# A change to a kernel

A Trainium2 kernel in raw Bass. Each change is traced through the code before it is run; then its result is given, and at the end why.

## The inputs

From the reference program:

~~~python
D_MODEL = 1024
BATCH = 1
SEQ = 256
DEPTH = 2
CTX_LEN = 256
GRID_W = 64
CONV_DIM = 512
CONV_K = 31
NA_HEADS = 8
HEAD_DIM = 64
NA_DIM = NA_HEADS * HEAD_DIM
NA_KH_MAX = 8
NA_KW = 16
ROPE_THETA = 10000.0
FFN_DIM = 2816
FFN_CONV_K = 3
N_BRANCH = 2
EPS = 1e-6
GLU_END = 2 * CONV_DIM
QKV_END = GLU_END + 3 * NA_DIM
IN_DIM = QKV_END + N_BRANCH * D_MODEL
N_META = 16
A_HEAD_DIM = 64
A_W = D_MODEL // 2
A_HEADS = A_W // A_HEAD_DIM
IDX_HEADS = 8
IDX_DIM = 64
TOPK_MAX = 256
B_HEAD_DIM = 64
B_HALF = B_HEAD_DIM // 2
B_W = D_MODEL // 4
B_HEADS = B_W // B_HEAD_DIM
C_HEAD_DIM = 64
C_W = D_MODEL // 4
C_HEADS = C_W // C_HEAD_DIM
RET_CHUNK = 128
ROPE_BASE = 10000.0
REL_BUCKETS = 32
REL_MAX_DIST = 128
D_FF = 4 * D_MODEL
Q_BLOCK = 128
IN_SIZES = (A_W, A_W, A_W, IDX_HEADS * IDX_DIM, IDX_DIM, IDX_HEADS, B_W, B_W, B_W, C_W, C_W, C_W, C_W)
IN_COLS = sum(IN_SIZES)
_first_inputs = second_inputs
_narrow_inputs = second_inputs
_drawn_inputs = setup_inputs
def setup_inputs(seed=0):
    out = dict(first_inputs(seed))
    for name, value in second_inputs(seed + 1).items():
        if name != "x":
            out[name + "_2"] = value
    return out
def setup_inputs(seed=0):
    import zlib
    import numpy as np
    out = dict(_drawn_inputs(seed))
    spreads = {}
    factors = {'na_rpb': 4.416, 'diff_lambda_2': 3.727}
    for name, (base, spread) in spreads.items():
        noise = np.random.default_rng([zlib.crc32(name.encode()), seed]).standard_normal(out[name].shape)
        drawn = base * np.exp(spread * noise) if base else spread * noise
        out[name] = jnp.asarray(drawn.astype(out[name].dtype))
    for name, factor in factors.items():
        out[name] = (out[name] * factor).astype(out[name].dtype)
    return out
~~~

## The kernel

This version passes the check below. Parts that the changes do not touch are left out, as marked.

~~~python
import math
from contextlib import ExitStack
import concourse.bass as bass
import numpy as np
from concourse import mybir
F32 = mybir.dt.float32
F32R = mybir.dt.float32r
ALU = mybir.AluOpType
ACT = mybir.ActivationFunctionType
AXX = mybir.AxisListType.X
P = 128
D = 1024
DC = D // P
SEQ = 256
CTX = 256
DEPTH = 2
# ... lines 17 to 19 left out
GRID_W = 64
CONV_C = 512 // P
TAPS = 31
HALO = TAPS // 2
HEADS = 8
HD = 64
QC = HEADS * HD // P
FF_C = 2816 // P
RPB_PAD = 128
T_BOTH = SEQ + CTX
# ... lines 30 to 38 left out
S1, S2, S0 = 0, N1, N1 + N2
S_ALL = N1 + N2 + N0
VLEN = 544
SLAB = 8 * P
# ... lines 43 to 51 stand in the diff
L2_FRONT = 23
L2_SLABS = L2_FRONT + 8 + DC + FF2_C + FF2_C
N_SLABS = DEPTH * (L1_SLABS + L2_SLABS)
# ... lines 55 to 64 left out
    PRM2[_name] = (_n, _n + _w)
    _n += _w
PRM2_N = _n
# ... lines 68 to 74 stand in the diff
    _n += _w
TAB_N = _n
def lambda_init(layer):
    return 0.8 - 0.6 * math.exp(-0.3 * layer)
def build(nc, A, out, marks):
# ... lines 80 to 88 left out
    def sem(name):
        if name not in sems:
            sems[name] = ctx.enter_context(nc.semaphore(name))
            counts[name] = 0
        return sems[name]
    def done(name, key, by=1):
        s = sem(GROUP.get(name, name))
        counts[GROUP.get(name, name)] += by
        assert (name, key) not in seen, (name, key)
        seen[name, key] = counts[GROUP.get(name, name)]
        return s, by
    def again(name, n):
        counts[name] += n
    def after(name, key, plus=0):
        at_ = SAME.get(name, name)
        return sem(GROUP.get(at_, at_)), marks.get((name, key), 1) + plus
    with ctx:
        top = [16512]
        def at(name, shape, dt, offset):
            t = nc.alloc_sbuf_tensor_at(name, [P, *shape], dt, offset=offset)
            return t[(slice(None),) * (len(shape) + 1)]
        def sb(name, shape, dt=F32):
            n = int(np.prod(shape)) * 4
            t = at(name, shape, dt, top[0])
            top[0] += -(-n // 32) * 32
            assert top[0] <= nc.sbuf_usable_end, name
            return t
        bank = [ctx.enter_context(nc.psum_tensor(f"bank{i}", [P, 512], F32)) for i in range(8)]
        lin, aux = bank[0:4], bank[4:8]
# ... lines 118 to 124 stand in the diff
        cvec = sb("cvec", [DC, 2])
        cth = sb("cth", [DC, 2])
        mod = sb("mod", [DEPTH, 6 * DC, 2])
        a1 = sb("a1", [DEPTH, DC, 2])
        a2 = sb("a2", [DEPTH, DC, 2])
# ... lines 130 to 138 left out
        rinv = at("rinv", [512], F32, work + 10240)
# ... lines 140 to 149 left out
        ada_part = at("ada_part", [2, 512], F32, work + 4096)
# ... lines 151 to 155 left out
        X = sb("X", [DC, T_BOTH])
        h_at = top[0]
        h_hi = sb("h_hi", [DC, T_BOTH], F32R)
        h_lo = sb("h_lo", [DC, T_BOTH], F32R)
        y_hi = at("y_hi", [DC, T_BOTH], F32R, h_at)
# ... lines 161 to 167 stand in the diff
        q_at = top[0]
        qT = sb("qT", [QC, T_BOTH])
        kT = sb("kT", [QC, T_BOTH])
        at_hi = at("at_hi", [QC, T_BOTH], F32R, q_at)
        at_lo = at("at_lo", [QC, T_BOTH], F32R, q_at + QC * T_BOTH * 4)
        V = sb("V", [4, 512])
        up_at = top[0]
        upad = sb("upad", [CONV_C, 2, SEQ + 2 * HALO])
# ... lines 176 to 180 left out
        cs = at("cs", [DC, 32], F32, top[0] - 2 * 256 * 4)
        tab1 = sb("tab1", [2 * SEQ + GRID_W])
        end1 = top[0]
        cos1, sin1, win = tab1[:, 0:SEQ], tab1[:, SEQ:2 * SEQ], tab1[:, 2 * SEQ:2 * SEQ + GRID_W]
# ... lines 185 to 213 left out
        KI, QI, QCR, KCR, QB, KB, QA, KA, GC = 0, 1, 5, 7, 9, 11, 13, 17, 21
# ... lines 215 to 217 left out
        oneh = at("oneh", [2, VLEN], F32, cv_at + VLEN * 4)
        relb = at("relb", [A_HEADS + B_HEADS], F32, cv_at + 3 * VLEN * 4)
# ... lines 220 to 226 stand in the diff
            a, b = PRM1[name]
            if c is None:
                return prm[:, layer, a:b]
            return prm[:, layer, a + c:a + c + 1] if type(plus) is int else prm[:, layer, bass.ds(a + c + plus, 1)]
# ... lines 231 to 239 left out
        def streams(ap, layer, lo=0, hi=SEQ):
# ... lines 241 to 244 left out
        def parts(layer):
            return [(s, slice(s * SEQ, (s + 1) * SEQ)) for s in range(2 if layer == 0 else 1)]
# ... lines 247 to 257 left out
        UNITS = [("c", h, 0) for h in range(C_HEADS)] + [("b", h, c) for h in range(B_HEADS) for c in range(2)]
# ... lines 259 to 294 left out
        def cols2(layer, key=False):
            return slice(META if layer and not key else 0, T2)
        def is_key(c):
            return c in (KI, KCR, KCR + 1, KB, KB + 1) or KA <= c < GC
        def has_values(t):
            return UNITS[t][0::2] != ("b", 0)
# ... lines 301 to 306 stand in the diff
            def load(i, it=None):
                plus = 0 if it is None else it * 8
                if i >= RING:
                    sp.wait_ge(sem("w_lo_ready"), i - RING + 1 + plus)
# ... lines 311 to 330 stand in the diff
                    load(start + b, it)
            for i in range(start + reps * 8, N_SLABS):
                load(i)
            for c in range(DC):
                sp.wait_ge(*after("out_ready", c))
# ... lines 336 to 343 stand in the diff
        def _(pool):
            def rest(q, it=None):
                plus = 0 if it is None else it * 8
                pool.wait_ge(sem("w_hi_ready"), q + 1 + plus)
                s = q % RING
                for p in range(LO_PIECES):
                    part = slice(p * SLAB // LO_PIECES, (p + 1) * SLAB // LO_PIECES)
                    i = pool.tensor_tensor(w_lo[:, s, part], raw[:, s, part], w_hi[:, s, part].bitcast(F32), ALU.subtract)
                i.then_inc(sem("w_lo_ready"), 1)
# ... lines 353 to 359 left out
        def _(act):
            nxt = [0]
            def round_weights(q, it=None):
                i, s = q, q % RING
                a, n = landed(i)
                act.wait_ge(a, n + (0 if it is None else it * (8 // RING) * 16))
                if q >= RING:
                    act.wait_ge(sem("slab_used"), q - RING + 1 + (0 if it is None else it * 8))
                act.activation(w_hi[:, s, :], raw[:, s, :], ACT.Copy).then_inc(sem("w_hi_ready"), 1)
# ... lines 369 to 372 left out
            def copy(dst, src, **kw):
                return act.activation(dst, src, ACT.Copy, **kw)
            tb = A["tables"]
            act.dma_start(cst[:, :], tb[:, TAB["ident"][0]:TAB["sel"][1]]).then_inc(*done("const_in", 0, 16))
            act.dma_start(cvec[:, :, :], A["cvec"]).then_inc(*done("const_in", 1, 16))
            act.dma_start(X[:, :, :], A["x_in"]).then_inc(*done("x_in", 0, 16))
            act.dma_start(prm[:, :, :], A["prm1"]).then_inc(*done("prm_in", 0, 16))
# ... lines 380 to 397 stand in the diff
                        off = ((layer * HEADS + h) * 7 + 3 - (2 * t + r)) * GRID_W * RPB_PAD + GRID_W - 1
                        src = bass.AP(by_offset.tensor, off, [[RPB_PAD - 1, GRID_W], [GRID_W * RPB_PAD, 4], [1, GRID_W]])
                        act.dma_start(biash[r * GRID_W:(r + 1) * GRID_W, h % 2, t, :]
                                      .rearrange("p (a b) -> p a b", a=4), src)\
# ... lines 402 to 404 left out
            def norm(tag, X_, T, k_ready, summed=True, slab=None):
                for c in range(DC):
                    if slab is not None:
                        ahead(slab + c)
                    if k_ready:
                        act.wait_ge(*after(*k_ready(c)))
                    if c >= (2 if summed else 3):
                        act.wait_ge(*after("norm_summed" if summed else "norm_added", (tag, c - 2)))
                    dst = rinv[:, 0:T] if not summed and c == 0 else sq[:, c % 2, 0:T]
                    act.activation(dst, X_[:, c, 0:T], ACT.Square).then_inc(*done("norm_sq", (tag, c)))
                if slab is not None:
                    ahead(slab + DC)
                act.wait_ge(*after("norm_summed", (tag, DC - 1)))
                root(rinv[:, 0:T], aux[0][:, 0:T], "norm_root", tag)
            def norm_round(tag, hi, shift, streams_):
                for c in range(DC):
                    act.wait_ge(*after("normed", (tag, c)))
                    for st, cols in streams_:
# ... lines 423 to 426 left out
                        i.then_inc(*(done("norm_hi", (tag, c)) if st == streams_[-1][0] else done("norm_hi_part", (tag, c, st))))
# ... lines 428 to 433 left out
            def network1(layer):
                T = n_tok(layer)
                first_slab = first["l1", layer]
                def shift(row):
                    return lambda c, st: mod[:, layer, row + c, st:st + 1]
                if layer == 0:
                    act.wait_ge(*after("x_in", 0))
# ... lines 441 to 456 stand in the diff
                        act.wait_ge(*after("chunk", (layer, "gate", n)))
                        act.activation(gates[:, n, 0:T], lin[n % 2][:, 0:T], ACT.Tanh, scale=0.5)\
# ... lines 459 to 485 left out
                    elif kind == "V":
                        act.wait_ge(*after("attn_pv", (layer, n)))
                        r = slice((n % 2) * HD, (n % 2) * HD + HD)
                        copy(at_hi[r, n // 2, 0:T], aux[3][r, 0:T]).then_inc(*done("attn_hi", (layer, n)))
                    elif kind == "var":
                        ahead(s + 2 * DC)
                        for c in range(CONV_C):
                            act.wait_ge(*after("conv_centred", (layer, c)))
                            if c >= 2:
# ... lines 495 to 502 stand in the diff
                    act.wait_ge(*after("chunk", (layer, "glu_g", c)))
                    if c >= 2:
                        act.wait_ge(*after("glu_out", (layer, c - 2)))
                    act.activation(glu_t[:, c % 2, 0:T], lin[(2 * c) % 4][:, 0:T], ACT.Tanh, scale=0.5)\
                        .then_inc(*done("glu_tanh", (layer, c)))
# ... lines 508 to 511 left out
                for c in range(2 * QC):
                    ahead(s)
                    act.wait_ge(*after("chunk", (layer, "qk", c)))
# ... lines 515 to 521 left out
                act.wait_ge(*after(f"rpb_rows{layer}", HEADS - 1))
                load_bias(layer, 0)
                for q in range(QKV_V_SLABS):
                    ahead(s + q)
                    ada_here(GLU_SLABS + 2 * QC + q)
                attend("Sx", 0)
                for tt in range(4):
# ... lines 529 to 538 stand in the diff
                act.wait_ge(*after("ln_var", (layer, CONV_C - 1)))
                root(rinv[:, 0:T], aux[1][:, 0:T], "ln_root", layer)
                for c in range(CONV_C + 1):
# ... lines 542 to 544 left out
                    if c:
                        act.wait_ge(*after("conv_silu", (layer, c - 1)))
                        copy(cv_hi[:, c - 1, 0:T], nb[:, c - 1, 0:T]).then_inc(*done("conv_hi", (layer, c - 1)))
                for m in range(DC):
                    ahead(s)
                    act.wait_ge(*after("merged", (layer, m)))
                    copy(y_hi[:, m, 0:T], nr[:, m % 2, 0:T]).then_inc(*done("merge_hi", (layer, m)))
                    s += 1
                s += DC
                if layer == 0:
# ... lines 555 to 561 stand in the diff
                    plus = 0 if it is None else it * 4
                    act.wait_ge(sem("up_out"), base_up + j + 1 + plus)
                    dst = fa_hi[:, j, :] if it is None else fa_hi[:, bass.ds(j + plus, 1), :].rearrange("p a t -> p (a t)")
                    copy(dst, lin[(2 * b + 1) % 4][:, 0:SEQ]).then_inc(*done("up_hi", (layer, j)))
                def up(j, b, it=None):
                    plus = 0 if it is None else it * 4
                    for w, buf in enumerate((up_a, up_g)):
# ... lines 569 to 572 left out
                        act.wait_ge(sem("slab_used"), s + 2 * j + w + 1 + plus * 2)
                        if j >= 2 or it is not None:
                            act.wait_ge(sem("up_out"), base_up + j - 1 + plus)
# ... lines 576 to 582 left out
                    act.wait_ge(sem("up_conv"), 2 * (base_up + j + 1) + plus * 2)
# ... lines 584 to 587 left out
                def second_network_tables():
                    act.wait_ge(*after("vec_out", 0))
                    act.dma_start(H[:, :, 0:META], A["meta"]).then_inc(*done("meta_in", 0, 16))
                    act.dma_start(wi_r[:, :, :], A["wi"][0]).then_inc(*done("wi_in", 0, 16))
                    act.dma_start(lamp[:, :], A["lam"][0:1, :].to_broadcast((P, P))).then_inc(*done("lam_in", 0, 16))
# ... lines 593 to 595 left out
                def down(j, b, it=None):
                    plus = 0 if it is None else it * 8
                    if it is not None or j >= 2:
                        act.wait_ge(sem("slab_used"), s_down + j - 1 + plus)
                    src = ffa[:, j, 0:T] if it is None else ffa[:, bass.ds(j + plus, 1), 0:T].rearrange("p a t -> p (a t)")
# ... lines 601 to 604 left out
                    copy(dn_hi[:, j % 2, 0:T], src).then_inc(*done("down_hi", (layer, j)))
# ... lines 606 to 651 left out
            def network2(layer):
# ... lines 653 to 673 left out
                for step in L2_PLAN:
                    kind, k = step[0:2]
                    if kind == "slab":
# ... lines 677 to 683 left out
                        else:
                            scale = HD ** -0.5 if QA <= c < KA or KCR <= c < QB else 32 ** -0.5 if QB <= c < KB else 1.0
# ... lines 686 to 717 left out
                    elif kind == "V" and has_values(k):
                        name, h, _ = UNITS[k]
# ... lines 720 to 744 left out
                def ff1(j, b, it=None):
# ... lines 746 to 751 left out
                    if it is not None or j >= 2:
                        act.wait_ge(sem("ff1_sq"), base + j - 1 + plus)
# ... lines 754 to 756 left out
                def ff1_hi(j, b, it=None):
                    plus = 0 if it is None else it * 8
                    act.wait_ge(sem("ff1_sq"), base + j + 1 + plus)
                    cols = cols2(layer)
                    dst = f2_hi[:, j, cols] if it is None else f2_hi[:, bass.ds(j + plus, 1), cols].rearrange("p a t -> p (a t)")
                    copy(dst, lin[b % 4][:, cols]).then_inc(*done("ff1_hi", (layer, j)))
# ... lines 763 to 787 left out
        def _(pe):
            readers = {}
            def claim(b):
                if b in readers:
                    pe.wait_ge(*after(*readers.pop(b)))
            def weights(i, it=None):
                pe.wait_ge(sem("w_lo_ready"), i + 1 + (0 if it is None else it * 8))
            def three(o, i, k, a_hi, a_lo, start, stop, col=None):
                s = i % RING
                hi, lo = w_hi[:, s, k * P:(k + 1) * P], w_lo[:, s, k * P:(k + 1) * P]
# ... lines 798 to 800 left out
            def chunk(i, b, T, a_hi, a_lo, key, reader, h_key=None, t0=0):
                weights(i)
                claim(b)
                for k in range(DC):
                    if h_key:
                        pe.wait_ge(*after("norm_lo", (h_key, k)))
                    mm = three(bank[b][:, t0:T], i, k, a_hi[:, k, t0:T], a_lo[:, k, t0:T], k == 0, k == DC - 1)
# ... lines 808 to 822 stand in the diff
            def made(i, b, key, reader):
                seen["chunk", key] = seen["slab_used", i]
                readers[b] = reader
            def norm_sum(tag, T, summed=True):
                claim(4)
                if not summed:
                    pe.wait_ge(*after("norm_added", (tag, DC - 1)))
                    pe.matmul(aux[0][:, 0:T], ones_d, rinv[:, 0:T], start=True, stop=True)\
                        .then_inc(*done("norm_summed", (tag, DC - 1)))
                for c in range(DC if summed else 0):
                    pe.wait_ge(*after("norm_sq", (tag, c)))
# ... lines 834 to 883 stand in the diff
                    s += 2
                for c in range(2 * QC):
                    Tq = T if c < QC else T_BOTH
                    chunk(s, c % 4, Tq, h_hi, h_lo, (layer, "qk", c), ("qk_out", (layer, c)))
# ... lines 888 to 891 left out
                for q in range(QKV_V_SLABS):
# ... lines 893 to 906 left out
                    ada_here(GLU_SLABS + 2 * QC + q)
                    if q == 2:
                        scores_x(layer, 0)
                    s += 1
# ... lines 911 to 917 stand in the diff
                    elif kind == "Sx":
                        scores_x(layer, n)
# ... lines 920 to 940 left out
                def attention_branch(m):
                    weights(s + m)
                    claim(m % 4)
                    if m == 0:
                        pe.wait_ge(*after("attn_lo", (layer, HEADS - 1)))
# ... lines 946 to 1044 left out
            def rope(layer, c):
                claim(5)
                src = qT[:, c, 0:SEQ] if c < QC else kT[:, c - QC, 0:SEQ]
# ... lines 1048 to 1287 left out
            def values2(layer, t):
                name, h, _ = UNITS[t]
# ... lines 1290 to 1307 left out
        def _(dve):
            def tt(o, a, b, op):
                return dve.tensor_tensor(o, a, b, op)
# ... lines 1311 to 1316 left out
            def inverse(ap, root, name, key):
                dve.wait_ge(*after(root, key))
                dve.reciprocal(ap, ap).then_inc(*done(name, key))
                dve.wait_ge(*after(name, key))
            def norm_add(tag, c, T):
                dve.wait_ge(*after("norm_sq", (tag, c)))
# ... lines 1323 to 1330 stand in the diff
                        h = hi[:, c, cols].bitcast(F32)
                        if shift is None:
                            i = tt(lo[:, c, cols], nb[:, c % 4, cols], h, ALU.subtract)
                        else:
                            i = stt(lo[:, c, cols], nb[:, c % 4, cols], shift(c, st), h, ALU.add, ALU.subtract)
                        i.then_inc(*(done("norm_lo", (tag, c)) if st == streams_[-1][0] else done("norm_lo_part", (tag, c))))
                for c in range(DC):
                    if c >= 4:
                        dve.wait_ge(*after("norm_lo", (tag, c - 4)))
                    for st, cols in streams_:
                        i = stt(nb[:, c % 4, cols], X_[:, c, cols], scale(c, st), rinv[:, cols], ALU.mult, ALU.mult)
                        i.then_inc(*(done("normed", (tag, c)) if st == streams_[-1][0] else done("normed_part", (tag, c))))
                    if c >= 2:
                        rest(c - 2)
                rest(DC - 2)
                rest(DC - 1)
            dve.memset(eps[:, :], EPS).then_inc(*done("eps_set", 0))
            dve.memset(cs[:, :, :], 0.0).then_inc(*done("c_silu_part", 0))
            dve.wait_ge(*after("c_tanh", 0))
            dve.wait_ge(*after("c_silu_part", 0))
# ... lines 1351 to 1370 stand in the diff
                    ts(gh[:, layer, 0, :, :], mod[:, layer, 2 * DC:3 * DC, :], 0.5, ALU.mult).then_inc(*done("mod_part", (layer, 4)))
                    dve.tensor_copy(gh[:, layer, 1, :, :], mod[:, layer, 5 * DC:6 * DC, :]).then_inc(*done("mod_ready", layer))
            def half_parameters(layer):
                for n, (name, lo, hi) in enumerate((("dw", 0, CONV_C * TAPS), ("lng", 0, CONV_C), ("lnb", 0, CONV_C),
# ... lines 1375 to 1377 left out
                fdw = par(layer, "fdw").rearrange("p (t c) -> p t c", t=3)[:, :, FF_C:2 * FF_C]
                ts(fdw, fdw, 0.5, ALU.mult).then_inc(*done("prm_half", (layer, 4)))
            def network1(layer):
# ... lines 1381 to 1412 stand in the diff
                        n = 2 if layer == 0 else 1
                        src = upad[:, c, 0:n, t:t + SEQ]
                        w = par(layer, "dw", c * TAPS + t)
                        dst = streams(cv[:, c, :], layer)
                        if t == 0:
# ... lines 1418 to 1421 left out
                            ts(dst, src, w, ALU.mult, par(layer, "dwb", c), ALU.add).then_inc(*done("conv_tap", (layer, c, t)))
                        else:
                            dve.wait_ge(*after("conv_tap", (layer, c, t - 1)))
                            stt(dst, src, w, dst, ALU.mult, ALU.add).then_inc(*done("conv_tap", (layer, c, t)))
                    del taps[:count]
                def biased_max(h, units):
# ... lines 1428 to 1434 left out
                    for u in units:
                        dve.wait_ge(*after("attn_score", (layer, h, u if u < 2 else 3)))
                        if u < 2:
                            ps = bank[sx_bank(h, u)]
                            tt(ps[:, 0:SEQ], ps[:, 0:SEQ], bh[:, u, :], ALU.add).then_inc(*done("attn_added", (layer, h, u)))
# ... lines 1440 to 1460 left out
                for c in range(2 * QC):
                    ada_here(GLU_SLABS + c)
                    src = qT[:, c, 0:SEQ] if c < QC else kT[:, c - QC, 0:SEQ]
                    dve.wait_ge(*after("rope_turn", (layer, c)))
                    tt(nt[:, c % 2, 0:SEQ], aux[1][:, 0:SEQ], sin1, ALU.mult).then_inc(*done("rope_part", (layer, c)))
                    tt(src, src, cos1, ALU.mult).then_inc(*done("rope_cos", (layer, c)))
                    dve.wait_ge(*after("rope_cos", (layer, c)))
                    dve.wait_ge(*after("rope_part", (layer, c)))
                    tt(src, src, nt[:, c % 2, 0:SEQ], ALU.add).then_inc(*done("rope_out", (layer, c)))
                    if c < 2 * QC - 1:
                        tap(TAPS_QK)
                for q in range(QKV_V_SLABS):
                    ada_here(GLU_SLABS + 2 * QC + q)
                    if q < QKV_V_SLABS - 1:
                        tap(TAPS_V)
# ... lines 1476 to 1481 stand in the diff
                        biased_max(h, [0, 1])
                    elif kind == "Sc":
# ... lines 1484 to 1498 left out
                for c in range(CONV_C + 2):
                    if c < CONV_C:
# ... lines 1501 to 1504 left out
                        ts(v, v, par(layer, "lnb", c), ALU.add).then_inc(*done("conv_affine", (layer, c)))
                    if 1 <= c <= CONV_C:
                        v = nb[:, c - 1, 0:T]
                        dve.wait_ge(*after("conv_tanh", (layer, c - 1)))
                        stt(v, sq[:, (c - 1) % 2, 0:T], 1.0, v, ALU.add, ALU.mult).then_inc(*done("conv_silu", (layer, c - 1)))
# ... lines 1510 to 1517 left out
                for m in range(DC):
                    dve.wait_ge(*after("chunk", (layer, "branch", m)))
# ... lines 1520 to 1528 left out
                    tt(nr[:, m % 2, 0:T], nt[:, 0, 0:T], nt[:, 1, 0:T], ALU.add).then_inc(*done("merged", (layer, m)))
# ... lines 1530 to 1533 left out
                for m in range(DC):
                    dve.wait_ge(*after("chunk", (layer, "mix", m)))
# ... lines 1536 to 1575 left out
                def up_rest(j, b, it=None):
                    plus = 0 if it is None else it * 4
                    dve.wait_ge(sem("up_hi"), j + 1 + plus)
                    hi, lo = (x[:, j, :] if it is None else x[:, bass.ds(j + plus, 1), :].rearrange("p a t -> p (a t)")
                              for x in (fa_hi, fa_lo))
                    tt(lo, lin[(2 * b + 1) % 4][:, 0:T], hi.bitcast(F32), ALU.subtract).then_inc(*done("up_split", j))
                def down(j, b, it=None):
                    plus = 0 if it is None else it * 8
                    dve.wait_ge(sem("down_hi"), base + j + 1 + plus)
                    src = ffa[:, j, 0:T] if it is None else ffa[:, bass.ds(j + plus, 1), 0:T].rearrange("p a t -> p (a t)")
# ... lines 1586 to 1622 left out
            def rope2(layer, c):
                cols = cols2(layer, is_key(c))
                src = pj[:, c, cols]
# ... lines 1626 to 1631 left out
            def biased_max(layer, t):
                name, h, _ = UNITS[t]
# ... lines 1634 to 1678 left out
            def network2(layer):
# ... lines 1680 to 1714 left out
                for step in VECTOR_PLAN:
# ... lines 1716 to 1722 left out
                    elif kind == "index":
                        h = k
                        dve.wait_ge(*after("index_relu", (layer, h)))
                        for t, (lo, n) in enumerate(((S1, N1), (S2, N2))):
                            w = wis[:, 8 * t + h:8 * t + h + 1]
                            src = relu2[:, h % 2, lo:lo + n]
# ... lines 1729 to 1793 left out
                def ff1(j, b, it=None):
                    plus = 0 if it is None else it * 8
                    dve.wait_ge(sem("ff1_relu"), base + j + 1 + plus)
# ... lines 1797 to 1800 left out
                def ff1_rest(j, b, it=None):
                    plus = 0 if it is None else it * 8
                    dve.wait_ge(sem("ff1_hi"), base + j + 1 + plus)
                    cols = cols2(layer)
                    hi, lo = (x[:, j, cols] if it is None else x[:, bass.ds(j + plus, 1), cols].rearrange("p a t -> p (a t)")
                              for x in (f2_hi, f2_lo))
                    tt(lo, lin[b % 4][:, cols], hi.bitcast(F32), ALU.subtract).then_inc(*done("ff1_out", (layer, j)))
# ... lines 1808 to 1817 left out
                for m in range(DC):
                    dve.wait_ge(*(after("ff2_sum", (layer, m)) if m < DC - 1 else after("chunk", (layer, "ff2"))))
                    tt(H[:, m, cols2(layer)], bank[m][:, cols2(layer)], H[:, m, cols2(layer)], ALU.add).then_inc(*done("ff2_out", (layer, m)))
# ... lines 1821 to 1838 left out
def shape_tables():
# ... lines 1840 to 1848 left out
    for name, half in (("perm1", 16), ("perm2", 32)):
        m = np.zeros((P, P))
        for j in range(P):
# ... lines 1852 to 1861 stand in the diff
    inv = (f(10000.0) ** (-np.arange(0, 32, 2, dtype=f) / f(32))).astype(f)
    ang = np.zeros((P, SEQ), f)
# ... lines 1864 to 1898 left out
def weight_stream(w):
# ... lines 1900 to 1921 left out
    for l in range(DEPTH):
        m = w["w_in_2"][l]
        at = {"qa": 0, "ka": 512, "va": 1024, "qi": 1536, "ki": 2048, "qb": 2120, "kb": 2376, "vb": 2632,
              "qc": 2888, "kc": 3144, "vc": 3400, "gc": 3656}
# ... lines 1926 to 1937 left out
        for c in range(FF2_C):
            slabs.append(tiles(w["w_ff1_2"][l], c * P))
# ... lines 1940 to 1947 stand in the diff
    w = {k: np.asarray(v) for k, v in inputs.items()}
    prm1, prm2 = [], []
    for l in range(DEPTH):
        dw = by_feature(w["conv_dw"][l]).transpose(0, 2, 1).reshape(P, -1)
# ... lines 1952 to 1959 left out
    rpb = np.zeros((DEPTH, HEADS, 15, RPB_PAD), w["na_rpb"].dtype)
# ... lines 1961 to 1983 left out
    _, marks = emit({})
# ... lines 1985 to 1988 left out
~~~

## The check

Each version is built for the chip and then run in the instruction-level simulator with its race detector on. The run must end, and the outputs must be finite and agree with the reference within bounds. A version can fail by a data race, a semaphore race, a deadlock, NaN or inf, wrong values, a read of memory that it has not written, or a refusal by the build. The simulator fills memory that was never written with NaN and refuses most reads of bytes that still belong to an earlier tile.

## Change 1, to the kernel above

~~~diff
--- before.py
+++ after.py
@@ -43,9 +43,11 @@
 RING = 4
 LO_PIECES = 2
 ADA_RING = 8
+ADA_UNIT = 4
+ADA_GROUP = 4
 ADA_UNITS = DEPTH * 6 * D // 512
-ADA_FIRST = 4
-ADA_BUBBLE = 6
+ADA_GROUPS = ADA_UNITS // ADA_GROUP
+ADA_BESIDE = 4
 GLU_SLABS = 2 * CONV_C
 QKV_V_SLABS = 4
 L1_SLABS = GLU_SLABS + 2 * QC + QKV_V_SLABS + 2 * DC + DC + DC + 2 * FF_C + FF_C
@@ -68,7 +70,7 @@
 TAB = {}
 _n = 0
 for _name, _w in (("ident", P), ("ones_d", P), ("ones_c", P), ("ones_h", P), ("perm1", P), ("perm2", P),
-                  ("sel", 2), ("cos1", SEQ), ("sin1", SEQ), ("win", GRID_W),
+                  ("sel", 8), ("cos1", SEQ), ("sin1", SEQ), ("win", GRID_W),
                   ("cos2", T2), ("sin2", T2), ("causal", N1 + N2), ("decay1", 4 * 384), ("decay0", 4 * T2),
                   ("onehot", VLEN), ("vmask", VLEN)):
     TAB[_name] = (_n, _n + _w)
@@ -118,7 +120,7 @@
         raw = sb("raw", [RING, SLAB])
         w_hi = sb("w_hi", [RING, SLAB], F32R)
         w_lo = sb("w_lo", [RING, SLAB], F32R)
-        cst = sb("cst", [6 * P + 2])
+        cst = sb("cst", [6 * P + 8])
         prm = sb("prm", [DEPTH, PRM1_N])
         prm2 = sb("prm2", [DEPTH, PRM2_N])
         fin_g = sb("fin_g", [2, DC])
@@ -161,7 +163,7 @@
         y_lo = at("y_lo", [DC, T_BOTH], F32R, h_at + DC * T_BOTH * 4)
         g_at = top[0]
         gates = sb("gates", [2 * DC, T_BOTH])
-        ada_raw = at("ada_raw", [ADA_RING, SLAB], F32, g_at)
+        ada_raw = at("ada_raw", [ADA_GROUP * ADA_UNIT, SLAB], F32, g_at)
         ffa = at("ffa", [FF_C, T_BOTH], F32, g_at)
         fa_hi = at("fa_hi", [FF_C, SEQ], F32R, g_at)
         fa_lo = at("fa_lo", [FF_C, SEQ], F32R, g_at + FF_C * SEQ * 4)
@@ -220,7 +222,7 @@
         wis, lam = small[:, 32:48], small[:, 96:104]
         ident = cst[:, 0:P]
         ones_d, ones_c, ones_h = (cst[:, i * P:(i + 1) * P] for i in (1, 2, 3))
-        perm1, perm2, sel = cst[:, 4 * P:5 * P], cst[:, 5 * P:6 * P], cst[:, 6 * P:6 * P + 2]
+        perm1, perm2, sel = cst[:, 4 * P:5 * P], cst[:, 5 * P:6 * P], cst[:, 6 * P:6 * P + 8]
         by_distance = nc.dram_tensor("bias_by_distance", (A_HEADS + B_HEADS, P, VLEN), F32).ap()
         by_offset = nc.dram_tensor("rpb_by_offset", (DEPTH, HEADS, 7, GRID_W, RPB_PAD), F32).ap()
         def par(layer, name, c=None, plus=0):
@@ -301,6 +303,13 @@
         def l2_bank(step):
             at_ = L2_AT[step[0], step[1], 0] if step[0] == "vals" else L2_AT[step]
             return at_ % 4
+        def ada_area(u):
+            return u if u < ADA_GROUP else u - ADA_GROUP if u < 7 else (u - 7) % 2
+        def ada_before(u):
+            return None if u < ADA_GROUP else u - ADA_GROUP if u < 7 else u - 3 if u < 9 else u - 2
+        def ada_landed(u):
+            uses = [v for v in range(u + 1) if ada_area(v) == ada_area(u)]
+            return f"ada_landed{ada_area(u)}", 16 * ADA_UNIT * len(uses)
         block = ctx.enter_context(nc.Block())
         @block.sync
         def _(sp):
@@ -311,20 +320,38 @@
                 src = A["wstream"][i] if it is None else A["wstream"][bass.ds(i + plus, 1)].rearrange("a p n -> (a p) n")
                 sp.dma_start(raw[:, i % RING, :], src).then_inc(sem(f"slab_landed{i % RING}"), 16)
             def load_ada(u):
-                for a in range(4 * u, 4 * u + 4):
-                    if a >= ADA_RING:
-                        sp.wait_ge(sem("ada_slab_read"), a - ADA_RING + 1)
-                    sp.dma_start(ada_raw[:, a % ADA_RING, :], A["wada"][a]).then_inc(sem(f"ada_landed{a % ADA_RING}"), 16)
-            for u in range(ADA_FIRST):
+                name, _ = ada_landed(u)
+                before = ada_before(u)
+                for q in range(ADA_UNIT):
+                    if before is not None:
+                        sp.wait_ge(sem("ada_slab_read"), ADA_UNIT * before + q + 1)
+                    sp.dma_start(ada_raw[:, ADA_UNIT * ada_area(u) + q, :], A["wada"][ADA_UNIT * u + q]).then_inc(sem(name), 16)
+            def spread_rows(layer, h):
+                off = ((layer * HEADS + h) * 15 + 4) * RPB_PAD
+                src = bass.AP(A["rpb"].tensor, off, [[RPB_PAD, 7], [0, GRID_W], [1, RPB_PAD]])
+                sp.dma_start(by_offset[layer, h], src).then_inc(*done(f"rpb_rows{layer}", h, 16))
+            for u in range(ADA_GROUP - 1):
                 load_ada(u)
-            for i in range(RING):
+            load(0)
+            load(1)
+            load_ada(ADA_GROUP - 1)
+            load(2)
+            load(3)
+            for u in range(ADA_GROUP, ADA_GROUP + 3):
+                load_ada(u)
+            for i in range(RING, 2 * RING):
                 load(i)
-            for u in range(ADA_FIRST, ADA_BUBBLE):
+            start = 2 * RING
+            for u in range(ADA_GROUP + 3, ADA_UNITS):
                 load_ada(u)
-            for i in range(ADA_UNITS - ADA_BUBBLE):
-                load_ada(ADA_BUBBLE + i)
-                load(RING + i)
-            start = RING + ADA_UNITS - ADA_BUBBLE
+                load(start)
+                if u % 2 and u // 2 - 3 < HEADS:
+                    spread_rows(0, u // 2 - 3)
+                start += 1
+            for h in range(HEADS):
+                load(start + h)
+                spread_rows(1, h)
+            start += HEADS
             reps = (N_SLABS - start) // 8
             with sp.Fori(0, reps) as it:
                 for b in range(8):
@@ -336,8 +363,6 @@
                 sp.dma_start(out[c * P:(c + 1) * P, :], nb[:, c % 4, 0:SEQ]).then_inc(*done(f"stored{c % 4}", c, 16))
             for c in range(DC - 4, DC):
                 sp.wait_ge(*after(f"stored{c % 4}", c))
-        def ada_landed(a):
-            return sem(f"ada_landed{a % ADA_RING}"), 16 * (a // ADA_RING + 1)
         def landed(i):
             return sem(f"slab_landed{i % RING}"), 16 * (i // RING + 1)
         @block.gpsimd
@@ -380,18 +405,13 @@
             act.dma_start(tab1[:, :], tb[:, TAB["cos1"][0]:TAB["win"][1]]).then_inc(*done("tab1_in", 0, 16))
             act.dma_start(prm2[:, :, :], A["prm2"]).then_inc(*done("const2_in", 0, 16))
             act.dma_start(fin_g[:, :, :], A["fin_g"]).then_inc(*done("const2_in", 1, 16))
-            def spread_rows(layer):
-                for h in range(HEADS):
-                    off = ((layer * HEADS + h) * 15 + 4) * RPB_PAD
-                    src = bass.AP(A["rpb"].tensor, off, [[RPB_PAD, 7], [0, GRID_W], [1, RPB_PAD]])
-                    act.dma_start(by_offset[layer, h], src).then_inc(*done(f"rpb_rows{layer}", h, 16))
             act.wait_ge(*after("const_in", 1))
             act.activation(cth[:, :, :], cvec[:, :, :], ACT.Tanh, scale=0.5).then_inc(*done("c_tanh", 0))
-            def ada_copy(u):
-                act.wait_ge(sem("ada_slab_read"), 4 * (u + 1))
-                if u >= 2:
-                    act.wait_ge(*after("ada_turned", u - 2))
-                copy(ada_part[:, u % 2, :], aux[2 + u % 2][:, :]).then_inc(*done("ada_part_out", u))
+            def ada_copy(g):
+                act.wait_ge(sem("ada_slab_read"), ADA_GROUP * ADA_UNIT * (g + 1))
+                if g >= 2:
+                    act.wait_ge(*after("ada_turned", g - 2))
+                copy(ada_part[:, g % 2, :], aux[2 + g % 2][:, :]).then_inc(*done("ada_part_out", g))
             def load_bias(layer, h):
                 for t in range(2):
                     for r in range(2):
@@ -441,16 +461,14 @@
                     act.wait_ge(*after("eps_set", 0))
                 norm((layer, 1), X, T_BOTH, None if layer == 0 else lambda c: ("down_out", (layer - 1, c)), layer == 0)
                 if layer == 0:
-                    spread_rows(0)
-                    for u in range(ADA_FIRST):
-                        ada_copy(u)
+                    for i in range(2):
+                        round_weights(i)
+                        nxt[0] += 1
+                    ada_copy(0)
                 ahead(first_slab)
                 if layer == 0:
-                    act.wait_ge(*after("ada_mod", ADA_FIRST - 1))
+                    act.wait_ge(*after("ada_mod", 0))
                 norm_round((layer, 1), h_hi, shift(0), parts(0))
-                if layer == 0:
-                    for u in range(ADA_FIRST, ADA_BUBBLE):
-                        ada_copy(u)
                 def attend(kind, n):
                     if kind == "gate":
                         ahead(s + n)
@@ -495,8 +513,8 @@
                                 act.wait_ge(*after("ln_var", (layer, c - 2)))
                             act.activation(sq[:, c % 2, 0:T], cv[:, c, 0:T], ACT.Square).then_inc(*done("ln_sq", (layer, c)))
                 def ada_here(i):
-                    if layer == 0 and i < ADA_UNITS - ADA_BUBBLE:
-                        ada_copy(ADA_BUBBLE + i)
+                    if layer == 0 and i and i % 4 == 0:
+                        ada_copy(i // 4)
                 s = first_slab
                 for c in range(CONV_C):
                     ahead(s)
@@ -529,10 +547,11 @@
                     act.wait_ge(*after("chunk", (layer, "v", tt)))
                     copy(V[:, tt, :], lin[tt][:, :]).then_inc(*done("v_out", (layer, tt)))
                 s += QKV_V_SLABS
-                if layer == 0:
-                    act.wait_ge(*after("ada_turned", ADA_UNITS - 1))
                 load_bias(layer, 1)
+                ada_here(GLU_SLABS + 2 * QC + QKV_V_SLABS)
                 attend("Sc", 0)
+                if layer == 0:
+                    act.wait_ge(*after("ada_turned", ADA_GROUPS - 1))
                 for step in L1_PLAN:
                     attend(*step)
                 s += 2 * DC
@@ -555,7 +574,6 @@
                     act.dma_start(oneh[0:32, 0, :], tb[0:32, TAB["onehot"][0]:TAB["onehot"][1]]).then_inc(*done("vec_in", 0, 16))
                     act.dma_start(oneh[0:12, 1, :], tb[0:12, TAB["vmask"][0]:TAB["vmask"][1]]).then_inc(*done("vec_in", 1, 16))
                     act.dma_start(relb[0:32, :], A["rel_bias"]).then_inc(*done("vec_in", 2, 16))
-                    spread_rows(1)
                 norm((layer, 2), X, T, lambda c: ("mix_out", (layer, c)), False, s - DC)
                 norm_round((layer, 2), h_hi, shift(3 * DC), parts(layer))
                 def up_hi(j, b, it=None):
@@ -808,15 +826,17 @@
                 mm.then_inc(*done("slab_used", i))
                 seen["chunk", key] = seen["slab_used", i]
                 readers[b] = reader
-            def first_chunks(i, T, a_hi, a_lo, tag):
-                for b in range(RING):
-                    weights(i + b)
-                    claim(b)
+            def first_chunks(i, T, a_hi, a_lo, tag, between=None):
                 for ks in (range(DC - 2), range(DC - 2, DC)):
+                    if between and ks[0]:
+                        between()
                     for b, k in [(b, k) for k in ks for b in range(RING)] if ks[0] == 0 else \
                             [(b, k) for b in range(RING) for k in ks]:
                         if b == 0:
                             pe.wait_ge(*after("norm_lo", (tag, k)))
+                        if k == 0:
+                            weights(i + b)
+                            claim(b)
                         mm = three(bank[b][:, 0:T], i + b, k, a_hi[:, k, 0:T], a_lo[:, k, 0:T], k == 0, k == DC - 1)
                         if k == DC - 1:
                             mm.then_inc(*done("slab_used", i + b))
@@ -834,50 +854,55 @@
                     pe.matmul(aux[0][:, 0:T], ones_d, sq[:, c % 2, 0:T], start=c == 0, stop=c == DC - 1)\
                         .then_inc(*done("norm_summed", (tag, c)))
                 readers[4] = ("norm_root", tag)
-            def ada_turn(u):
-                pe.wait_ge(*after("ada_part_out", u))
+            def ada_turn(g):
+                pe.wait_ge(*after("ada_part_out", g))
                 for j in range(4):
-                    mm = pe.matmul(aux[2 + u % 2][:, 2 * j:2 * j + 2], ada_part[:, u % 2, j * P:(j + 1) * P], sel,
+                    mm = pe.matmul(aux[2 + g % 2][:, 8 * j:8 * j + 8], ada_part[:, g % 2, j * P:(j + 1) * P], sel,
                                    start=True, stop=True)
-                mm.then_inc(*done("ada_turned", u))
-                readers[6 + u % 2] = ("ada_mod", u)
+                mm.then_inc(*done("ada_turned", g))
+                readers[6 + g % 2] = ("ada_mod", g)
             def ada(u):
-                claim(6 + u % 2)
-                for q in range(4):
-                    a = 4 * u + q
-                    pe.wait_ge(*ada_landed(a))
+                group, part = divmod(u, ADA_GROUP)
+                if part == 0:
+                    claim(6 + group % 2)
+                name, n = ada_landed(u)
+                pe.wait_ge(sem(name), n)
+                for q in range(ADA_UNIT):
+                    a = ADA_UNIT * u + q
+                    raw_ = ada_raw[:, ADA_UNIT * ada_area(u) + q, :]
+                    k = 2 * part + q // 2
                     for j in range(2):
-                        k = 2 * q + j
-                        g = 32 * (k % 4)
-                        mm = pe.matmul(aux[2 + u % 2][g:g + 32, :], cs[:, k, :], ada_raw[:, a % ADA_RING, j * 512:(j + 1) * 512],
-                                       start=k < 4, stop=k >= 4, tile_position=(0, g))
+                        g = 32 * (2 * (q % 2) + j)
+                        mm = pe.matmul(aux[2 + group % 2][g:g + 32, :], cs[:, k, :], raw_[:, j * 512:(j + 1) * 512],
+                                       start=k == 0, stop=k == DC - 1, tile_position=(0, g))
                     mm.then_inc(*done("ada_slab_read", a))
-                if u and u != ADA_FIRST:
-                    ada_turn(u - 1)
-                if u == ADA_FIRST - 1:
-                    ada_turn(u)
             def network1(layer):
                 T = n_tok(layer)
                 norm_sum((layer, 1), T_BOTH, summed=layer == 0)
                 if layer == 0:
-                    for u in range(ADA_BUBBLE):
+                    for u in range(ADA_GROUP):
                         ada(u)
+                    ada_turn(0)
                 def ada_here(i):
-                    if layer == 0 and i < ADA_UNITS - ADA_BUBBLE:
-                        ada(ADA_BUBBLE + i)
-                    elif layer == 0 and i == ADA_UNITS - ADA_BUBBLE:
-                        ada_turn(ADA_UNITS - 1)
+                    if layer:
+                        return
+                    u = i + 3
+                    if u % ADA_GROUP == 0:
+                        ada_turn(u // ADA_GROUP - 1)
+                    ada(u)
                 s = first["l1", layer]
-                if layer:
-                    first_chunks(s, T, h_hi, h_lo, (layer, 1))
+                first_chunks(s, T, h_hi, h_lo, (layer, 1), None if layer else lambda: ada(ADA_GROUP))
+                if layer == 0:
+                    ada(ADA_GROUP + 1)
+                    ada(ADA_GROUP + 2)
                 for c in range(CONV_C):
                     b = (2 * c) % 4
                     g, a = (layer, "glu_g", c), (layer, "glu_a", c)
-                    if layer and c < 2:
+                    if c < 2:
                         made(s, b, g, ("glu_tanh", (layer, c)))
                         made(s + 1, b + 1, a, ("glu_out", (layer, c)))
                     else:
-                        chunk(s, b, T, h_hi, h_lo, g, ("glu_tanh", (layer, c)), (layer, 1) if c == 0 else None)
+                        chunk(s, b, T, h_hi, h_lo, g, ("glu_tanh", (layer, c)))
                         ada_here(2 * c)
                         chunk(s + 1, b + 1, T, h_hi, h_lo, a, ("glu_out", (layer, c)))
                         ada_here(2 * c + 1)
@@ -911,7 +936,10 @@
                 for tt in range(4):
                     seen["chunk", (layer, "v", tt)] = seen["slab_used", s - 1]
                     readers[tt] = ("v_out", (layer, tt))
+                ada_here(GLU_SLABS + 2 * QC + QKV_V_SLABS)
                 scores_c(layer, 0)
+                if layer == 0:
+                    ada_turn(ADA_GROUPS - 1)
                 for kind, n in L1_PLAN:
                     if kind == "gate":
                         chunk(s + n, n % 2, T, h_hi, h_lo, (layer, "gate", n), ("gate_out", (layer, n)))
@@ -1323,8 +1351,9 @@
                 if c > 1:
                     dve.wait_ge(*after("norm_added", (tag, c - 1)))
                 tt(rinv[:, 0:T], rinv[:, 0:T], sq[:, c % 2, 0:T], ALU.add).then_inc(*done("norm_added", (tag, c)))
-            def norm(tag, X_, T, hi, lo, scale, shift, streams_):
-                inverse(rinv[:, 0:T], "norm_root", "norm_rinv", tag)
+            def norm(tag, X_, T, hi, lo, scale, shift, streams_, invert=True):
+                if invert:
+                    inverse(rinv[:, 0:T], "norm_root", "norm_rinv", tag)
                 def rest(c):
                     dve.wait_ge(*after("norm_hi", (tag, c)))
                     for st, cols in streams_:
@@ -1351,20 +1380,20 @@
             ts(cth[:, :, :], cth[:, :, :], 1.0, ALU.add, 0.5, ALU.mult).then_inc(*done("c_silu_part", 1))
             dve.wait_ge(*after("c_silu_part", 1))
             tt(cs[:, :, 0:2], cth[:, :, :], cvec[:, :, :], ALU.mult).then_inc(*done("c_silu", 0))
-            def ada_mod(u):
-                layer, n = divmod(u, 12)
-                dve.wait_ge(*after("ada_turned", u))
-                rows = slice(4 * n, 4 * n + 4)
-                b = par(layer, "bada")[:, rows].unsqueeze(2).to_broadcast((P, 4, 2))
-                tt(mod[:, layer, rows, :], aux[2 + u % 2][:, 0:8].rearrange("p (c s) -> p c s", s=2), b, ALU.add)\
-                    .then_inc(*done("ada_mod", u))
-                if n == 3:
-                    dve.wait_ge(*after("ada_mod", u))
+            def ada_mod(g):
+                layer, n = divmod(g, ADA_GROUPS // DEPTH)
+                dve.wait_ge(*after("ada_turned", g))
+                rows = slice(16 * n, 16 * n + 16)
+                b = par(layer, "bada")[:, rows].rearrange("p (g j) -> p g j", g=4).unsqueeze(3).to_broadcast((P, 4, 4, 2))
+                tt(mod[:, layer, rows, :].rearrange("p (g j) s -> p g j s", g=4),
+                   aux[2 + g % 2][:, 0:32].rearrange("p (j g s) -> p g j s", j=4, g=4), b, ALU.add)\
+                    .then_inc(*done("ada_mod", g))
+                dve.wait_ge(*after("ada_mod", g))
+                if n == 0:
                     for st in range(2):
                         stt(a1[:, layer, :, st], mod[:, layer, DC:2 * DC, st], 1.0, par(layer, "n1g"), ALU.add, ALU.mult)\
                             .then_inc(*done("scale1_ready", (layer, st)))
-                if n == 11:
-                    dve.wait_ge(*after("ada_mod", u))
+                if n == 2:
                     for st in range(2):
                         stt(a2[:, layer, :, st], mod[:, layer, 4 * DC:5 * DC, st], 1.0, par(layer, "n2g"), ALU.add, ALU.mult)\
                             .then_inc(*done("mod_part", (layer, st)))
@@ -1381,32 +1410,31 @@
                 T = n_tok(layer)
                 if layer:
                     dve.wait_ge(*after("down_done", layer - 1))
-                dve.memset(upad[:, :, :, 0:HALO], 0.0).then_inc(*done("halo", (layer, 0)))
-                dve.memset(upad[:, :, :, HALO + SEQ:], 0.0).then_inc(*done("halo", (layer, 1)))
                 def scale(of):
                     return lambda c, st: of[:, layer, c, st:st + 1]
                 def shift(row):
                     return lambda c, st: mod[:, layer, row + c, st:st + 1]
                 def ada_here(i):
-                    if layer == 0 and i <= ADA_UNITS - ADA_BUBBLE:
-                        ada_mod(ADA_BUBBLE + i - 1)
-                if layer == 0:
-                    for u in range(ADA_FIRST):
-                        ada_mod(u)
+                    if layer == 0 and i > 2 and i % 4 == 2:
+                        ada_mod(i // 4)
+                if layer == 0:
                     dve.wait_ge(*after("x_in", 0))
+                    inverse(rinv[:, 0:T_BOTH], "norm_root", "norm_rinv", (layer, 1))
+                    ada_mod(0)
                 dve.wait_ge(*after("scale1_ready", (layer, 1)))
-                norm((layer, 1), X, T_BOTH, h_hi, h_lo, scale(a1), shift(0), parts(0))
-                if layer == 0:
-                    for u in range(ADA_FIRST, ADA_BUBBLE - 1):
-                        ada_mod(u)
+                norm((layer, 1), X, T_BOTH, h_hi, h_lo, scale(a1), shift(0), parts(0), layer > 0)
+                dve.memset(upad[:, :, :, 0:HALO], 0.0).then_inc(*done("halo", (layer, 0)))
+                dve.memset(upad[:, :, :, HALO + SEQ:], 0.0).then_inc(*done("halo", (layer, 1)))
                 for c in range(CONV_C):
-                    ada_here(2 * c)
+                    if c >= 2:
+                        ada_here(2 * c)
                     dve.wait_ge(*after("glu_tanh", (layer, c)))
                     dve.wait_ge(*after("chunk", (layer, "glu_a", c), ))
                     n = 2 if layer == 0 else 1
                     stt(upad[:, c, 0:n, HALO:HALO + SEQ], streams(glu_t[:, c % 2, :], layer), 1.0,
                         streams(lin[(2 * c + 1) % 4], layer), ALU.add, ALU.mult).then_inc(*done("glu_out", (layer, c)))
-                    ada_here(2 * c + 1)
+                    if c >= 2:
+                        ada_here(2 * c + 1)
                 taps = [(c, t) for c in range(CONV_C) for t in range(TAPS)]
                 def tap(count):
                     for c, t in taps[:count]:
@@ -1476,6 +1504,7 @@
                 biased_max(0, [0, 1])
                 tap(TAPS_V)
                 if layer == 0:
+                    ada_mod(ADA_GROUPS - 1)
                     biased_max(0, [2, 3])
                 for kind, h in L1_PLAN:
                     if kind == "Sx":
@@ -1852,10 +1881,10 @@
             low = j % (2 * half) < half
             m[j + half if low else j - half, j] = -1 if low else 1
         put(name, m)
-    sel = np.zeros((P, 2))
+    sel = np.zeros((P, 8))
     for g in range(4):
         for s in range(2):
-            sel[32 * g + s, s] = 1
+            sel[32 * g + s, 2 * g + s] = 1
     put("sel", sel)
     f = np.float32
     pos = np.arange(SEQ)
@@ -1940,8 +1969,8 @@
         slabs += list(w["w_ff2_2"][l].reshape(FF2_C, P, D))
     return np.stack(slabs)
 def ada_stream(w_ada):
-    w = w_ada.reshape(DEPTH, DC // 2, 2, P, 12, 512).transpose(0, 4, 1, 3, 2, 5)
-    return w.reshape(DEPTH * 12 * (DC // 2), P, SLAB)
+    w = w_ada.reshape(DEPTH, DC, P, 3, 2, SLAB).transpose(0, 3, 1, 4, 2, 5)
+    return w.reshape(DEPTH * 3 * DC * 2, P, SLAB)
 def kernel(**inputs):
     import concourse.bacc as bacc
     from concourse.bass_utils import run_bass_kernel_spmd as run
~~~

### Trace

1. Hunks in diff order.
   - Constants: 24 units in 6 groups of 4 units, with 4 slabs per unit.
   - `sel` goes from 2 to 8 columns, in `TAB`, `cst` and the slice.
   - `ada_raw` goes from 8 to 16 slabs at `g_at`.
   - `ada_area` and `ada_before` are new, and `ada_landed` is redefined per area, with semaphores `ada_landed0..3`.
   - SP: new load order, and `spread_rows` moves to this queue.
   - ACT: `ada_copy` per group, `ada_here` at multiples of 4, and the wait on the last `ada_turned` moves from before `load_bias(layer, 1)` to after `attend("Sc", 0)`.
   - PE: `first_chunks` also serves layer 0, `ada` accumulates a group in bank 6 or 7, and there is a new turn.
   - DVE: `ada_mod` per group, the upad memsets move after the norm, and `ada_mod(5)` is late.
   - Host: `sel` and `ada_stream` layouts.

2. `ada_raw` footprint. 16 slabs of 4096 B are 65536 B. From `g_at`, gates take 32768, qT 8192, kT 8192, V 8192, then upad 9152. Area 0 and area 1 are gates, area 2 is qT and kT, and area 3 is V and the first 8192 B of upad. Area 3 serves u=3 only. DVE runs `ada_mod(0)` (waits `ada_turned` 0, after `ada(3)` on PE) before the upad memsets, which now follow the norm. Area 2 serves u=2 and 6. `ada(6)` precedes every qk chunk on PE, and qT is written only after such a chunk. V is written later still. Gates are written inside `L1_PLAN`, after ACT's `after("ada_turned", ADA_GROUPS - 1)`. These overlaps are ordered.

3. Ring reuse. u=4,5,6 wait for the slabs of 0,1,2. u=7 (area 0) waits on 4, u=8 (area 1) on 5, u=9 on 7, u=23 on 21. Each is the last user of its area. The landed value is 64 per use, and the next use's first DMA needs an `ada_slab_read` that PE posts only after its full landed wait. One semaphore for four DMAs is therefore awaited only at full count, with no later increment possible before it.

4. Unit coverage. PE does 0..3, 4 between the parts of `first_chunks`, then 5 and 6. `ada_here(i)` does u=i+3 for i=4..20, giving 7..23. Turns: u=8 at i=5 gives turn 1, u=20 at i=17 gives turn 4, and turn 5 comes after `scores_c`. ACT copies at i=4,8,12,16,20 as groups 1..5, waiting 32..96. The wait of 32 at i=4 is met by u=7 on PE at i=4. DVE mods come at i=6,10,14,18 and last. Each consumer stands behind its producer.

5. Could SP, ACT and PE wait in a circle around `rpb_rows0`? `spread_rows(0,7)` is issued at u=21, after `load_ada(21)` (needs u=19 read, PE i=16) and `load(22)` (needs `w_lo_ready` 19, so slab 18 rounded). ACT waits for these rows before its V loop. The body of `ahead` is left out, but `first_chunks` on layer 1 needs slabs s..s+3 before any chunk ends, so `ahead(s)` must round s+3. `ahead(15)` then rounds slab 18, which needs only slab 14 used. PE reaches `ada(19)` with slab 16 and the qk_out reads, and the turns before it wait only for ACT copies that stand ahead of the rows wait. The chain completes, with nothing to spare.

6. Opening. SP loads slabs 0,1, unit 3, slabs 2,3. ACT rounds 0 and 1, copies group 0 after units 0..3, then rounds on. Loads 4..7 need `w_lo_ready` 1..4, none of which depends on unit 7. `between` fires at `ks[0]` = 6 and unit 4 lands without any chunk finished. No cycle.

7. Values. Slab 2k+half within a group holds columns 1024*half. PE uses k = 2*part + q//2 and strip 2*(q%2)+j, so strip g holds columns 512g. The turn writes column 8j+2g+s, and DVE reads "(j g s)" into row 16n+4g+j. `bada` is viewed the same way. Group n=0 covers rows 0..15 (shift and scale of norm 1), and n=2 covers 32..47, which contains `4*DC..6*DC`. Four strips of one bank are different quadrants, so each `start` clears only its own bits, as the Trainium skill's PSUM page states for bank × quadrant. The numbers agree.

8. DVE operand shape: the new `tt` has three free dimensions, (4,4,2), PSUM strides 2, 8, 1, with one PSUM input only. Existing memsets of upad use three free dimensions too, and the skill names 3-D patterns for tensor_tensor. Nothing printed refuses it.

9. Banks 6 and 7 during V. The banks of `scores_x` and `scores_c` are left out, so whether they avoid bank 7, where group 5 accumulates from i=17 to 20, cannot be closed.

10. The removed wait. Old ACT code had `after("ada_turned", ADA_UNITS - 1)` directly before `load_bias(layer, 1)`. What did it guard besides gates? `load_bias(0,1)` writes `biash[..., h % 2, t, :]`, slot 1. A slot is 2 x 256 x 4 = 2048 B. `cs` is placed at `top[0] - 2 * 256 * 4`, the final 2048 B of what lines 176 to 180 allocate. Those lines are left out, but the expression is exactly one `biash` slot. `cs` must also sit in memory idle through GLU, qk and V, and slot 1 is idle then, while `load_bias(0,0)` fills slot 0. So `cs` very likely lies in slot 1 of biash.

11. Is the new write ordered against readers of `cs`? Every `ada` matmul takes `cs[:, k, :]` as stationary operand. ACT's last knowledge before `load_bias(0,1)`:
   - `ada_copy(4)` waits `ada_slab_read` 80, so units 0..19;
   - `chunk v` is the mark of the last V slab's matmul, which on PE covers units 20 and 21 (i=17, 18).

   Unit 22 (i=19) follows that matmul, and unit 23 (i=20) follows the V loop. Nothing in the printed `load_bias` waits before its `act.dma_start`. `ada_here(20)`, with the wait for 96, comes only after it. The DMA into slot 1 is therefore unordered with 16 matmuls of units 22 and 23 that read `cs`.

12. Could something else order it? `rpb_rows0` shows unit 19 read at most. SP imposes nothing on the ACT queue here. The wait after `attend("Sc", 0)` is too late. No edge closes it. On a schedule where the data lands early, layer 1's last modulation group would also be wrong, but the detector needs no such timing.

13. Weighing. Areas, counts, layout and the slab circle hold. The open risk is `load_bias(0, 1)` running ahead of the last reads of `cs`. It depends on `cs` aliasing biash slot 1, which the 2048 B offset and the old wait's place both suggest. A second, weaker risk is the unseen score banks, also a conflict over memory. The forecast is a data race between the bias DMA and the PE reads of `cs`.

Verdict before the run: it fails with a data race (chance of passing: 24 in 100).

### Result

The version failed with a data race.

~~~text
RaceCondition: Single-core race (core 0)
WRITE(biash_101) without proper synchronization with prior op READ(cs_102) which is PE instruction #698, but this WRITE is only synchronized with PE instructions through #694. The current op is SDMA packets on HWDGE queue of Activation (qActDynamicHW) engines 0,1,2,3,4,5,6,7,8,9,10,11,12,13,14,15 (#11 on engine 0).
Prior Instruction I-4741 :  PE Matmult out=[dt.float32@bank7_set+49152:[[512, 32], [1, 512]]] in=[dt.float32@ada_raw_88_set+5632:[[16384, 128], [1, 512]], dt.float32@cs_102_set+128:[[256, 128], [1, 32]]] start_tensor_calc=False stop_tensor_calc=False tile_size=(128, 32) tile_position=(0, 96)  update:S[ada_slab_read]++1
Current Instruction I-715 : ACT DMACopy out=[dt.float32@biash_101_set+512:[[1024, 64], [64, 4], [1, 64]]] in=[dt.float32@rpb_by_offset_set+81983:[[127, 64], [8192, 4], [1, 64]]] queue=qActDynamicHW mode=Copy oob_is_err=True cce_op=AluOpType.bypass single_packet=False ant_dge_precooked=False  update:S[bias_in1]+=16
~~~

## Trying a fix

Step 11 of the trace found it: ACT's write of `biash` slot 1 (`biash_101`, +512) is ordered with PE only through #694. #698, in bank 7, reads `cs_102` at +128, hence `k` = 4 of unit 22. The write needs `ada_copy(5)`'s wait for 96 first.

~~~diff
--- before.py
+++ after.py
@@ -548,6 +548,6 @@
                     copy(V[:, tt, :], lin[tt][:, :]).then_inc(*done("v_out", (layer, tt)))
                 s += QKV_V_SLABS
+                ada_here(GLU_SLABS + 2 * QC + QKV_V_SLABS)
                 load_bias(layer, 1)
-                ada_here(GLU_SLABS + 2 * QC + QKV_V_SLABS)
                 attend("Sc", 0)
                 if layer == 0:
~~~

`ada_here(20)` waits for `ada_slab_read` 96, which every `cs` matmul precedes, so the DMA behind it is ordered. PE reaches `ada(23)` before `scores_c` and needs no slot 1 bias for it, so no printed wait closes a circle. No bytes or counts change. The left-out score banks and the users of memory near `ada_part` could still hide a second conflict with the later group 5. Chance of passing: 74 in 100.

The patched version passed the check.

The run confirms that `ada_copy(5)`'s wait for 96 orders the slot 1 DMA; the patched version was not run on a chip. It cures the fault and gives up that DMA's overlap with units 22 and 23. "hence `k` = 4 of unit 22" is too short: bank 7 and `k` = 4 also fit units 6 and 14, which ACT's wait for 80 covers. Worries about score banks and `ada_part` were guesses at left-out lines.

## Why change 1 failed

The deciding rule comes from the code and the message: where a DMA overwrites bytes that another engine reads, and no barrier stands between, a semaphore wait must join the write to the last of those reads. Before the change, `after("ada_turned", ADA_UNITS - 1)` in front of `load_bias(layer, 1)` did so. A chip could be harmed, since the Trainium skill's overview calls unsynced access to the same memory a real hazard; layer 1's last modulation group could be wrong (not run).

The trace in hindsight. The trace's forecast was right. Step 11 decided it, with step 10 supplying the overlap. Step 10 inferred from the size 2048 B, with the allocation lines left out, that `cs` lies in slot 1; the message and the run bear it out. Step 9 left bank 7 open on unseen score banks. The patched version keeps that code, and the check raised nothing there. The load circle of step 5 and the operand of step 8 also stand unchanged in the patched version.

To carry over. When a wait is moved past a write to aliased memory, list every earlier read and write of the aliased bytes that the wait covered, and check that what still orders the write reaches the last of them on each engine and every DMA among them.
